# A change to a kernel

A Trainium2 kernel in raw Bass. Each change is traced through the code before it is run; then its result is given, and at the end why.

## The inputs

From the reference program:

~~~python
D_MODEL = 2048
BATCH = 1
SEQ = 256
DEPTH = 1
CHUNK = 64
D_MIX = D_MODEL
D_A = D_MIX // 2
D_B = D_MIX // 4
D_C = D_MIX - D_A - D_B
CONV_A = 3
GMLP_BLOCK = 128
HEADS_B = 4
HEAD_DIM_B = D_B // HEADS_B
CONV_C = 31
D_IN = 3 * D_A + 2 * D_B + 2 * D_C
N_EXPERTS = 32
N_GROUPS = 8
EXPERTS_PER_GROUP = N_EXPERTS // N_GROUPS
TOP_K = 2
D_EXPERT = D_MODEL // 4
MOE_BLOCK = 256
LN_EPS = 1e-5
DEEPNORM_ALPHA = (2 * DEPTH) ** 0.25
DEEPNORM_BETA = (8 * DEPTH) ** -0.25
kernel_name = "hybrid_conv_gmlp_conformer_grouped_moe_deepnorm"
_drawn_inputs = setup_inputs
def setup_inputs(seed: int = 0) -> dict:
    key = jax.random.key(seed)
    ks = jax.random.split(key, 24)
    L, D, E, F = DEPTH, D_MODEL, N_EXPERTS, D_EXPERT
    nrm = lambda k, shape, scale: jax.random.normal(k, shape, jnp.float32) * scale
    return {
        "x": nrm(ks[0], (BATCH, SEQ, D), 1.0),
        "ln_in_g": 1.0 + nrm(ks[1], (D,), 0.02),
        "ln_in_b": nrm(ks[2], (D,), 0.02),
        "w_in": nrm(ks[3], (L, D, D_IN), D ** -0.5),
        "conv_a": nrm(ks[4], (L, CONV_A, D_A), CONV_A ** -0.5),
        "gate_ws": nrm(ks[5], (L, HEADS_B, GMLP_BLOCK, GMLP_BLOCK), GMLP_BLOCK ** -0.5),
        "gate_bs": 1.0 + nrm(ks[6], (L, HEADS_B, GMLP_BLOCK), 0.1),
        "ln_v_g": 1.0 + nrm(ks[7], (L, D_B), 0.02),
        "ln_v_b": nrm(ks[8], (L, D_B), 0.02),
        "conv_c": nrm(ks[9], (L, CONV_C, D_C), CONV_C ** -0.5),
        "conv_c_b": nrm(ks[10], (L, D_C), 0.02),
        "ln_c_g": 1.0 + nrm(ks[11], (L, D_C), 0.02),
        "ln_c_b": nrm(ks[12], (L, D_C), 0.02),
        "w_out": nrm(ks[13], (L, D_MIX, D), DEEPNORM_BETA * D_MIX ** -0.5),
        "ln1_g": 1.0 + nrm(ks[14], (L, D), 0.02),
        "ln1_b": nrm(ks[15], (L, D), 0.02),
        "w_router": nrm(ks[16], (D, E), D ** -0.5),
        "b_router": nrm(ks[17], (E,), 0.01),
        "w1": nrm(ks[18], (L, E, D, F), D ** -0.5),
        "w3": nrm(ks[19], (L, E, D, F), D ** -0.5),
        "w2": nrm(ks[20], (L, E, F, D), DEEPNORM_BETA * F ** -0.5),
        "ln2_g": 1.0 + nrm(ks[21], (L, D), 0.02),
        "ln2_b": nrm(ks[22], (L, D), 0.02),
    }
def setup_inputs(seed=0):
    import zlib
    import numpy as np
    out = dict(_drawn_inputs(seed))
    spreads = {}
    factors = {'ln_v_g': 8.0,
     'ln_v_b': 14.447,
     'conv_c_b': 3.38,
     'ln_c_g': 13.762,
     'ln_c_b': 8.0,
     'ln2_g': 7.641,
     'ln2_b': 7.818}
    for name, (base, spread) in spreads.items():
        noise = np.random.default_rng([zlib.crc32(name.encode()), seed]).standard_normal(out[name].shape)
        drawn = base * np.exp(spread * noise) if base else spread * noise
        out[name] = __import__('jax').numpy.asarray(drawn.astype(out[name].dtype))
    for name, factor in factors.items():
        out[name] = (out[name] * factor).astype(out[name].dtype)
    return out
~~~

## The kernel

This version passes the check below. Parts that the changes do not touch are left out, as marked.

~~~python
from contextlib import ExitStack
import concourse.bass as bass
from concourse import mybir
P = 128
F32 = mybir.dt.float32
F32R = mybir.dt.float32r
I32 = mybir.dt.int32
ALU = mybir.AluOpType
ACT = mybir.ActivationFunctionType
AX_X = mybir.AxisListType.X
EPS = 1e-5
ALPHA = 2.0 ** 0.25
FAR = 1e30
def hybrid_layer(nc, x, ln_in_g, ln_in_b, w_in, conv_a, gate_ws, gate_bs, ln_v_g, ln_v_b,
                 conv_c, conv_c_b, ln_c_g, ln_c_b, w_out, ln1_g, ln1_b, w_router, b_router,
                 w1, w3, w2, ln2_g, ln2_b, out):
    _, SEQ, D = x.shape
    TT = SEQ // P
    KT = D // P
    TAPS_A, D_A = conv_a.shape[1:]
    TAPS_C, D_C = conv_c.shape[1:]
# ... lines 22 to 24 left out
    E = w_router.shape[1]
    FE = w1.shape[3]
    FT = FE // P
    CW = 512
    CT = CW // P
    NG, GE = 8, 4
    CAP = 64
    BLOCKS = SEQ // CAP
    PAIRS = E // 2
    NC = D // CW
    N_IN = w_in.shape[2] // CW
    N_OUT = NC
    N_MIX = N_IN + N_OUT
    STEP_UNITS = 12
    SLOTS = 8
# ... lines 40 to 47 left out
    UNITS = KT // UNIT
    U_LEN = UNIT * CW
    UNIT_FLOATS = 2 * U_LEN
# ... lines 51 to 63 left out
    with ExitStack() as ctx:
        def sb(name, shape, dt=F32):
            return ctx.enter_context(nc.sbuf_tensor(name, shape, dt))
        def sem(name):
            return ctx.enter_context(nc.semaphore(name))
# ... lines 69 to 72 left out
        slot0 = sb("slot0", [P, UNIT_FLOATS])
        area_a = sb("area_a", [P, TT, D])
        area_b = sb("area_b", [P, TT, D])
# ... lines 76 to 80 left out
        psum = ctx.enter_context(nc.psum_tensor("psum", [P, 8, CW], F32))
# ... lines 82 to 104 left out
        at = 0
# ... lines 106 to 117 left out
        ident = sb("ident", [P, P])
        ones = sb("ones", [P, P])
        mean_w = sb("mean_w", [P, P])
        before = sb("before", [P, P])
        slot_no = sb("slot_no", [P, 2 * TT, CAP])
        group_key = sb("group_key", [P, TT, NG])
        table_scratch = sb("table_scratch", [P, 2])
        fold = sb("fold", [P, E])
        b_rt = sb("b_rt", [P, E])
        stats = sb("stats", [P, TT, NC, 6])
        mv = sb("mv", [P, TT, 2])
        rstd = sb("rstd", [P, TT, 4])
        v_stats = sb("v_stats", [P, TT, 6])
        c_rstd = sb("c_rstd", [P, 2, SEQ])
        rank = sb("rank", [P, TT, (BLOCKS + 1) * E])
        gate = sb("gate", [P, TT, (BLOCKS + 1) * E])
        one_hot = sb("one_hot", [P, 2, TT, 2 * CAP])
        one_hot_t = sb("one_hot_t", [P, TT, P], F32R)
        slot_gate = sb("slot_gate", [P, 1])
        overflow = sb("overflow", [P, 1], I32)
        flat_d = area_d[:].rearrange("p k s -> p (k s)")
        y_sb = flat_d[:, 0:NC * CW].rearrange("p (b d) -> p b d", b=NC)
        y_high, y_low = (nc.alloc_sbuf_tensor_at(f"y_{name}", [P, 2, CW], F32R, offset=d_at + 4 * 2 * CW * i)
                         for i, name in enumerate(("high", "low")))
# ... lines 142 to 148 stand in the diff
        w_sums, logit_rows = (one_hot[:, 1, t, 0:2 * E].rearrange("p (r e) -> p r e", r=2) for t in range(2))
        logit_bias = one_hot[:, 0].rearrange("p t s -> p (t s)")[:, 0:TT * E]
        slots = [slot0[:], flat_g, ring[:, SLOTS - 3, :]] + [ring[:, i, :] for i in range(SLOTS - 3)]
        rows_1 = router_w[0:2 * NC, 0:CW]
        logit_part = c_rstd[:, 0, :]
        gathered = area_c[:].rearrange("p k s -> p (k s)")[:, 0:KT * P].rearrange("p (k s) -> p k s", k=KT)
        s_rt, s_g2, s_gain = sem("router_weights_loaded"), sem("ln2_rows_loaded"), sem("gain_loaded")
        s_x = [sem(f"x_loaded{t}") for t in range(TT)]
        s_small, s_ws, s_g, s_vrow, s_out = (
            sem(n) for n in ("rows_loaded", "ws_loaded", "ln_rows_loaded", "v_rows_loaded", "stored"))
        raw_loaded = [sem(f"raw_unit_loaded{i}") for i in range(UNITS)]
        s_ln, ln_turned, ln_chan_ready = sem("ln_rows_loaded_small"), sem("ln_rows_turned"), sem("ln_chan_ready")
# ... lines 161 to 167 stand in the diff
        units_done = sem("units_done")
        experts_done = sem("expert_units_done")
        drained = [sem(f"psum_drained{i}") for i in range(3)]
        extra_ready, extra_drained = sem("extra_ready"), sem("extra_drained")
        dve_step = sem("dve_step")
        var_ready, root_ready = sem("var_ready"), sem("root_ready")
        scale_ready, normed, stats_done = sem("norm_scale_ready"), sem("normed"), sem("stats_done")
# ... lines 175 to 179 left out
        x1_ready, rows_scaled = sem("scaled_x1_ready"), sem("ln1_rows_scaled")
# ... lines 181 to 189 left out
        slot_gates_ready, slot_gates_kept = sem("slot_gates_ready"), sem("slot_gates_kept")
        y_high_ready, gates_done = sem("y_high_ready"), sem("token_gates_ready")
        gather_ready, gather_drained = sem("gather_ready"), sem("gather_drained")
        silu_ready, hidden_ready = sem("silu_ready"), sem("hidden_ready")
        ht_ready, ht_drained = sem("hidden_t_ready"), sem("hidden_t_drained")
# ... lines 195 to 201 stand in the diff
        def channel_psum(n):
            return chunk_psum(n).rearrange("p b (c s) -> p (b c) s", s=SEQ)
        def spread(row):
            return row.partition_broadcast(P)
        def group_of(g, t):
            half, r = divmod(g, 2)
            rows_of = area_a[:, t, half * D // 2:(half + 1) * D // 2].rearrange("p (s k) -> p k s", s=P)
            return (area_b[:, t, g * CW:(g + 1) * CW].rearrange("p (k s) -> p k s", k=UNIT),
                    rows_of[:, r * UNIT:(r + 1) * UNIT])
        block = ctx.enter_context(nc.Block())
        @block.sync
        def _(sp):
            for t in range(TT):
                sp.dma_start(area_a[:, t, :], x[0, t * P:(t + 1) * P, :]).then_inc(s_x[t], 16)
                if t == 0:
                    for r, src in enumerate((ln_in_g, ln_in_b)):
                        sp.dma_start(ln_rows[r * KT:(r + 1) * KT, :],
                                     src.rearrange("(k p) -> k p", p=P)).then_inc(s_ln, 16)
            for u in range(N_UNITS):
                n, q = divmod(u, UNITS)
                if n < N_IN:
                    src = w_in[0][:, in_cols[n]:in_cols[n] + CW]
                else:
                    src = w_out[0][:, (n - N_IN) * CW:(n - N_IN + 1) * CW]
                if u >= UNITS:
                    sp.wait_ge(units_done, u - UNITS + 1)
                sp.dma_start(raw_unit(u), src.rearrange("(q k p) c -> q p k c", q=UNITS, p=P)[q]).then_inc(
                    raw_loaded[q], 16)
                if u == UNITS - 1:
                    sp.dma_start(area_g[:, 0, :], spread(ln_in_g)).then_inc(s_g, 16)
                    sp.dma_start(area_g[:, 1, :], spread(ln_in_b)).then_inc(s_g, 16)
            sp.wait_ge(units_done, UNITS * (N_IN + 1))
            for r, src in enumerate((ln1_g[0], ln1_b[0])):
                sp.dma_start(gain[:, r, :].rearrange("p (h k) -> p h k", h=2),
                             src.rearrange("(h p k) -> p h k", h=2, p=P)).then_inc(s_gain, 16)
            sp.wait_ge(w_sums_ready, 1)
            for r, src in enumerate((ln1_g[0], ln1_b[0])):
                sp.dma_start(rows_1[r * NC:(r + 1) * NC, :], src.rearrange("(c w) -> c w", w=CW)).then_inc(s_rows, 16)
            def load_expert_unit(m, j, pair):
                sp.dma_start(slots[m % SLOTS], half_matrix(j, pair)).then_inc(loaded[m % SLOTS], 16)
            def half_matrix(j, pair):
                part, i = divmod(j, 2)
                return (w1, w3, w2)[part // 2][0, 2 * pair + i].rearrange("(h p r) d -> h p (r d)", h=2, p=P)[part % 2]
            def unit_used(it, j):
                if j < STEP_UNITS - 2:
                    sp.wait_ge(experts_done, (STEP_UNITS - 1) * it + j // 2 * 2 + 2)
                else:
                    sp.wait_ge(y_ready, NC * it + NC)
            load_expert_unit(0, 0, 0)
            sp.wait_ge(y_b_done, 1)
            sp.wait_ge(yc_done, CT)
            load_expert_unit(1, 1, 0)
            load_expert_unit(2, 2, 0)
            sp.wait_ge(units_done, N_UNITS - 2)
            load_expert_unit(3, 3, 0)
            sp.wait_ge(units_done, N_UNITS)
# ... lines 258 to 275 stand in the diff
                with sp.Fori(1, BLOCKS) as b:
                    with sp.Fori(0, PAIRS // TWO) as i2:
                        for n in range(TWO * STEP_UNITS):
# ... lines 279 to 300 stand in the diff
            nc.gpsimd.memset(mean_w[:], 1.0 / D_C).then_inc(consts, 1)
            pool.wait_ge(consts, 1)
            nc.gpsimd.affine_select(out=ident[:], in_=ones[:], compare_op=ALU.is_equal, fill=0.0, base=0,
                                    pattern=[[-1, P]], channel_multiplier=1).then_inc(consts, 1)
            nc.gpsimd.affine_select(out=before[:], in_=ones[:], compare_op=ALU.is_gt, fill=0.0, base=0,
                                    pattern=[[1, P]], channel_multiplier=-1).then_inc(consts, 1)
            nc.gpsimd.iota(slot_no[:], pattern=[[0, 2 * TT], [1, CAP]], base=1, channel_multiplier=0,
# ... lines 308 to 314 left out
            def input_low(k):
                pool.wait_ge(in_high, TT * k + 1)
                tiles = slice(4 * k, 4 * k + 4)
                nc.gpsimd.tensor_tensor(in_part[1][:, tiles, 0:P], area_d[:, tiles, 0:P],
                                        in_part[0][:, tiles, 0:P].bitcast(F32), ALU.subtract).then_inc(in_low_pool, 1)
            input_low(0)
            for k in range(1, GROUPS):
# ... lines 322 to 333 stand in the diff
            pe.wait_ge(consts, CONSTS)
            def turn_rows(ready, t):
                for g in range(KT // 4):
                    if g % 2 == 0:
                        pe.wait_ge(ready, 2 * t + g // 2 + 1)
                    for j in range(4):
                        k = 4 * g + j
                        mm = pe.transpose(psum[:, 4 * t + g, j * P:(j + 1) * P],
                                          area_b[:, t, k * P:(k + 1) * P], ident[:])
                    mm.then_inc(extra_ready, 1)
            pe.wait_ge(s_ln, 16 * 2)
            pe.transpose(psum[:, 7, 0:2 * KT], ln_rows, ident[0:2 * KT, 0:2 * KT]).then_inc(ln_turned, 1)
            turn_rows(normed, 0)
            pe.wait_ge(ln_chan_ready, 1)
            turn_rows(normed, 1)
# ... lines 349 to 403 left out
            pe.transpose(psum[:, 6, CT * ROWS:CT * ROWS + 2 * KT], ln_rows,
                         ident[0:2 * KT, 0:2 * KT]).then_inc(extra_ready, 1)
# ... lines 406 to 439 left out
            def turn_sums(c):
# ... lines 441 to 446 left out
                for t in range(TT):
# ... lines 448 to 453 left out
                    for j in range(CT):
                        at = c * CW + j * P
# ... lines 456 to 478 left out
            def spread_rows(c):
# ... lines 480 to 483 left out
                elif c >= 2:
                    pe.wait_ge(x1_ready, c - 1)
                for r in range(2):
                    one_row = ident[0:2 * NC, r * NC + c:r * NC + c + 1].to_broadcast([2 * NC, P])
# ... lines 488 to 508 left out
            def arrived(i2, s, j):
                fills = TWO * STEP_UNITS // SLOTS
                pair = [STEP_UNITS * s + j // 2 * 2 + i for i in range(2)]
                if j % 2 == 0:
                    for n in pair:
                        pe.wait_ge(loaded[n % SLOTS], 16 * fills * i2 + 16 * (n // SLOTS + 1))
                return [slots[n % SLOTS] for n in pair]
            def combine(it, c):
                if c == 0:
                    pe.wait_ge(gt_drained, it + 1)
                    pe.wait_ge(y_drained, NC * it + 2)
                else:
                    pe.wait_ge(y_drained, NC * it + c + 1)
                    pe.wait_ge(comb_added, NC * it + c)
                for t in range(TT):
                    pe.matmul(psum[:, 4 + t, :], one_hot_t[:, t, :], y_high[:, c % 2, :], start=True, stop=False)
                    mm = pe.matmul(psum[:, 4 + t, :], one_hot_t[:, t, :], y_low[:, c % 2, :], start=False, stop=True)
                mm.then_inc(comb_ready, 1)
            def combine_last(c):
                it = PAIRS - 1
                if c == 0:
                    pe.wait_ge(gt_drained, it + 1)
                pe.wait_ge(y_drained, NC * it + c + 1)
# ... lines 532 to 540 stand in the diff
                for t in range(TT):
                    mm = pe.matmul(psum[:, 3, 0:2], one_hot[:, b, t, :], gate[:, t, bass.ds(2 * it, 2)],
                                   start=t == 0, stop=t == TT - 1)
                mm.then_inc(slot_gates_ready, 1)
            def step(i2, s, behind, ahead, first=False, last=False):
                it = TWO * i2 + s
                for j in range(2 * UNITS):
                    if j < UNITS:
                        pe.wait_ge(gather_drained, 4 * it + j + 1)
                    w = [half.rearrange("p (k f) -> p k f", f=CW) for half in arrived(i2, s, j)]
                    for k in range(UNIT):
                        kk = UNIT * (j % UNITS) + k
                        r = kk % (2 * UNIT)
                        for i in range(2):
                            mm = pe.matmul(psum[i * CAP:(i + 1) * CAP, j // UNITS, :],
                                           gathered[:, kk, i * CAP:(i + 1) * CAP], w[i][:, r, :],
                                           start=kk == 0, stop=kk == KT - 1)
                    mm.then_inc(experts_done, 1)
                    if j == 1:
# ... lines 560 to 562 left out
                        if first:
# ... lines 564 to 569 left out
                    if first and 3 <= j < 3 + NC:
# ... lines 571 to 576 left out
                for f in range(FT):
                    mm = pe.transpose(psum[:, 0, f * P:(f + 1) * P], hidden[:, f * P:(f + 1) * P], ident[:])
                mm.then_inc(ht_ready, 1)
                for t in range(TT):
                    mm = pe.transpose(psum[:, 1, t * P:(t + 1) * P], one_hot[:, s, t, :], ident[:])
                mm.then_inc(gt_ready, 1)
                pe.wait_ge(ht_drained, it + 1)
                if behind:
# ... lines 585 to 594 stand in the diff
                                           hidden_t[:, f, i * CAP:(i + 1) * CAP], w[i][:, f % 2, c, :],
                                           start=f == 0, stop=f == FT - 1)
                        if f == FT - 1:
                            mm.then_inc(y_ready, 1)
                    if f < FT - 1:
                        mm.then_inc(experts_done, 1)
            pe.wait_ge(onehot_ready, 1)
            for g in range(2):
                pe.wait_ge(normed, 2 * TT + TT * (g + 1))
# ... lines 604 to 611 stand in the diff
                pe.wait_ge(onehot_ready, PAIRS + 1)
                pe.wait_ge(ht_drained, PAIRS)
                pe.wait_ge(gt_drained, PAIRS)
                pe.wait_ge(comb_added, NC * PAIRS)
                gather(PAIRS, 0, 0)
                gather(PAIRS, 0, 1)
                with pe.Fori(PAIRS // TWO, BLOCKS * PAIRS // TWO) as i2:
                    for s in range(TWO):
                        pe.wait_ge(comb_added, NC * (TWO * i2 + s))
                        pe.wait_ge(gt_drained, TWO * i2 + s)
# ... lines 622 to 630 stand in the diff
            for r, src in enumerate((conv_c_b, ln_c_g, ln_c_b)):
                act.dma_start(rows[TAPS_C + r:TAPS_C + r + 1, :], src).then_inc(s_small, 16)
            for h in range(2):
                act.dma_start(rows[ROW_A + h * TAPS_A:ROW_A + (h + 1) * TAPS_A, :],
                              conv_a[0][:, h * CW:(h + 1) * CW]).then_inc(s_small, 16)
            act.dma_start(ws_raw[:], gate_ws[0].rearrange("h i j -> i h j")).then_inc(s_ws, 16)
            act.dma_start(b_rt[:], spread(b_router)).then_inc(s_vrow, 16)
            act.dma_start(w_rt, w_router.rearrange("(k p) e -> p k e", p=P)).then_inc(s_rt, 16)
            def root(n, t):
                act.wait_ge(var_ready, n)
                act.activation(rstd[:, t, 1], rstd[:, t, 0], ACT.Sqrt).then_inc(root_ready, 1)
            def normalise_tile(t):
                act.wait_ge(scale_ready, t + 1)
                for h in range(2):
                    cols = slice(h * D // 2, (h + 1) * D // 2)
                    act.activation(area_b[:, t, cols], area_a[:, t, cols], ACT.Identity,
                                   scale=rstd[:, t, 2:3], bias=rstd[:, t, 3:4]).then_inc(normed, 1)
            def normalise_group(g):
                for t in range(TT):
                    dst, src = group_of(g, t)
                    act.activation(dst, src, ACT.Identity,
                                   scale=rstd[:, t, 2:3], bias=rstd[:, t, 3:4]).then_inc(normed, 1)
# ... lines 653 to 659 left out
            def input_plain(g):
                t, k = divmod(4 * g, KT)
                act.wait_ge(extra_ready, g + 1)
                for j in range(4):
                    ins = act.activation(area_d[:, k + j, t * P:(t + 1) * P], psum[:, g, j * P:(j + 1) * P],
                                         ACT.Identity, scale=ln_chan[:, 0, k + j:k + j + 1],
                                         bias=ln_chan[:, 1, k + j:k + j + 1])
                ins.then_inc(h_cm_ready[1], 1)
            def input_high(g):
# ... lines 669 to 671 left out
                at = slice(k, k + 4), slice(t * P, (t + 1) * P)
                act.activation(in_part[0][:, at[0], at[1]], area_d[:, at[0], at[1]], ACT.Copy).then_inc(in_high, 1)
# ... lines 674 to 678 left out
            for r, src in enumerate((ln1_g[0], ln1_b[0])):
                act.dma_start(ln_rows[r * KT:(r + 1) * KT, :],
                              src.rearrange("(k p) -> k p", p=P)).then_inc(s_ln, 16)
# ... lines 682 to 691 left out
            def load_rows():
                act.wait_ge(h0_ready, 2 * TT)
                act.dma_start(v_rows[:, 0, :], spread(ln_v_g[0])).then_inc(s_vrow, 16)
                act.dma_start(v_rows[:, 1, :], spread(ln_v_b[0])).then_inc(s_vrow, 16)
                act.dma_start(gate_shift, spread(gate_bs[0])).then_inc(s_vrow, 16)
# ... lines 697 to 721 left out
            def silu_c():
                act.wait_ge(c_norm, 1)
                for c in range(CT):
                    act.activation(area_d[:, 12 + c, :], yc[:, c, :], ACT.Silu,
                                   scale=chan[:, c, TAPS_C + 1:TAPS_C + 2],
                                   bias=chan[:, c, TAPS_C + 2:TAPS_C + 3]).then_inc(yc_done, 1)
# ... lines 728 to 782 left out
            act.wait_ge(scale_ready, TT * 2)
            for g in range(UNITS // 2):
                normalise_group(g)
            def keep_gathered(it, groups):
                for g in groups:
                    act.wait_ge(gather_ready, 4 * it + g + 1)
                    for k in range(4 * g, 4 * g + 4):
                        ins = act.activation(gathered[:, k, :], psum[:, 2 + g % 2, k % 4 * P:(k % 4 + 1) * P],
                                             ACT.Identity, scale=gain[:, 0, k:k + 1], bias=gain[:, 1, k:k + 1])
                    ins.then_inc(gather_drained, 1)
            def keep_y_high(it, c):
                act.wait_ge(y_ready, NC * it + c + 1)
                if c >= 2:
                    act.wait_ge(comb_ready, NC * it + c - 1)
                act.activation(y_high[:, c % 2, :], psum[:, 4 + c, :], ACT.Copy).then_inc(y_high_ready, 1)
            def keep_y_last(c):
                act.wait_ge(y_ready, NC * (PAIRS - 1) + c + 1)
                act.activation(y_sb[:, c, :], psum[:, 4 + c, :], ACT.Copy).then_inc(y_drained, 1)
            def keep_slot_gates(it):
                act.wait_ge(slot_gates_ready, it + 1)
                act.activation(slot_gate[0:CAP], psum[0:CAP, 3, 0:1], ACT.Copy)
                act.activation(slot_gate[CAP:P], psum[CAP:P, 3, 1:2], ACT.Copy).then_inc(slot_gates_kept, 1)
            def step(it, behind, ahead):
# ... lines 806 to 813 left out
                act.wait_ge(experts_done, (STEP_UNITS - 1) * it + UNITS)
# ... lines 815 to 818 left out
                act.activation(hidden_t, psum[:, 0, :].rearrange("p (f s) -> p f s", f=FT),
                               ACT.Copy).then_inc(ht_drained, 1)
                act.wait_ge(gt_ready, it + 1)
                act.activation(one_hot_t[:], psum[:, 1, 0:TT * P].rearrange("p (t s) -> p t s", t=TT),
# ... lines 823 to 827 left out
            for it in range(PAIRS):
                step(it, it > 0, it < PAIRS - 1)
# ... lines 830 to 833 left out
            with act.If(more > 0):
                keep_gathered(PAIRS, (0, 1))
                with act.Fori(PAIRS, BLOCKS * PAIRS) as it:
                    step(it, False, True)
                    for c in range(NC):
                        keep_y_high(it, c)
                act.nop()
# ... lines 841 to 849 stand in the diff
            steps = [0]
            def link(ins):
                steps[0] += 1
                ins.then_inc(dve_step, 1)
                dve.wait_ge(dve_step, steps[0])
            def variance(t):
                v.tensor_scalar(rstd[:, t, 0], mv[:, t, 1], EPS, None, ALU.add).then_inc(var_ready, 1)
            def inverse_root(n, t):
                dve.wait_ge(root_ready, n)
                link(v.reciprocal(rstd[:, t, 2], rstd[:, t, 1]))
            def norm_scale(n, one):
                inverse_root(n, one)
                v.scalar_tensor_tensor(out=rstd[:, one, 3], in0=mv[:, one, 0], scalar=-1.0, in1=rstd[:, one, 2],
                                       op0=ALU.mult, op1=ALU.mult).then_inc(scale_ready, one.stop - one.start)
            def scale_shift(t, h):
                dve.wait_ge(s_g, 32)
                cols = slice(h * D // 2, (h + 1) * D // 2)
                dst = area_b[:, t, cols]
                dve.wait_ge(normed, 2 * t + h + 1)
                link(v.tensor_tensor(dst, dst, area_g[:, 0, cols], ALU.mult))
                v.tensor_tensor(dst, dst, area_g[:, 1, cols], ALU.add).then_inc(h0_ready, 1)
            for t in range(TT):
                dve.wait_ge(s_x[t], 16)
                for c in range(NC):
                    link(v.bn_stats(stats[:, t, c, :], area_a[:, t, c * CW:(c + 1) * CW]))
# ... lines 875 to 880 left out
            def input_low(q):
                tiles = slice(4 * q, 4 * q + 4)
                dve.wait_ge(in_high, TT * (q + 1))
                v.tensor_tensor(in_part[1][:, tiles, P:SEQ], area_d[:, tiles, P:SEQ],
                                in_part[0][:, tiles, P:SEQ].bitcast(F32), ALU.subtract).then_inc(in_low, 1)
            def input_plain(g):
                t, k = divmod(4 * g, KT)
                dve.wait_ge(extra_ready, g + 1)
                for j in range(4):
                    ins = v.tensor_scalar(area_d[:, k + j, t * P:(t + 1) * P],
                                          psum[:, g, j * P:(j + 1) * P], ln_chan[:, 0, k + j:k + j + 1],
                                          ln_chan[:, 1, k + j:k + j + 1], ALU.mult, ALU.add)
                ins.then_inc(h_cm_ready[0], 1)
            def low(u):
                dve.wait_ge(high_ready, u + 1)
                v.tensor_tensor(w_low[u % UNITS][:], raw_unit(u), w_high[u % SPLITS][:].bitcast(F32),
                                ALU.subtract).then_inc(low_ready, 1)
# ... lines 898 to 915 left out
            def conv_c_taps(first, end):
                for k in range(first, end):
                    for c in range(CT):
# ... lines 919 to 921 left out
                        src = glu[:, c, k:k + SEQ]
                        if k == 0:
                            ins = v.tensor_scalar(yc[:, c, :], src, tap, chan[:, c, TAPS_C:TAPS_C + 1],
                                                  ALU.mult, ALU.add)
                        else:
                            ins = v.scalar_tensor_tensor(out=yc[:, c, :], in0=src, scalar=tap, in1=yc[:, c, :],
                                                         op0=ALU.mult, op1=ALU.add)
                        ins.then_inc(conv_c_step, 1)
# ... lines 930 to 936 left out
            def v_normalise():
# ... lines 938 to 940 left out
                v.tensor_scalar(v_tm[:, 1, :], v_ps[:, 1, :], mv[:, 1, 0:1], rstd[:, 1, 2:3],
                                ALU.subtract, ALU.mult).then_inc(drained[2], 1)
# ... lines 943 to 945 left out
                v.tensor_tensor(v_tm, v_tm, v_rows[:, 1:2, :].to_broadcast([P, TT, CW]),
                                ALU.add).then_inc(vn_ready, 1)
            def gate_b():
# ... lines 949 to 951 left out
                v.tensor_tensor(work[:, :, P:SEQ], z[:, :, P:SEQ], gate_shift, ALU.add).then_inc(z_used, 1)
                dve.wait_ge(z_used, 1)
                dve.wait_ge(drained[0], 2)
                v.tensor_tensor(area_d[:, 8:12, :], work, u_cm, ALU.mult).then_inc(y_b_done, 1)
            def norm_c_difference():
# ... lines 957 to 959 left out
                v.tensor_tensor(sigm, yc, yc, ALU.mult).then_inc(c_sq, 1)
            def norm_c():
                dve.wait_ge(c_var, 1)
                v.tensor_scalar(c_rstd[:, 0, :], psum[:, 7, 0:SEQ], EPS, None, ALU.add).then_inc(c_varused, 1)
                dve.wait_ge(root_ready, 4)
                link(v.reciprocal(c_rstd[:, 0, :], c_rstd[:, 1, :]))
                v.tensor_tensor(yc, yc, c_rstd[:, 0:1, :].to_broadcast([P, CT, SEQ]), ALU.mult).then_inc(c_norm, 1)
            def router_weights():
# ... lines 968 to 973 left out
                v.tensor_reduce(w_sums[:, 1, :], w_rt.rearrange("p k e -> p e k"), AX_X,
                                ALU.add).then_inc(w_sums_ready, 1)
            def gated_input(a):
# ... lines 977 to 979 left out
                v.tensor_tensor(gated_x[:, :, PAD_A:], plain, channel_psum(n + 1), ALU.mult).then_inc(drained[2], 1)
                dve.wait_ge(drained[2], 2 + a)
                dve.wait_ge(y_b_done, 1)
            def conv_a_taps(a, begin, end):
                first = CT * TAPS_A * a
                for k in range(begin, end):
                    for c in range(CT):
# ... lines 987 to 989 left out
                        src = gated_x[:, c, k:k + SEQ]
                        if k == 0:
                            ins = v.tensor_scalar(work[:, c, :], src, tap, None, ALU.mult)
                        else:
                            ins = v.scalar_tensor_tensor(out=work[:, c, :], in0=src, scalar=tap, in1=work[:, c, :],
# ... lines 995 to 1007 left out
            def residual(n):
                cols = slice((n - N_IN) * CW, (n - N_IN + 1) * CW)
# ... lines 1010 to 1112 left out
            for t in range(TT):
                ins = v.scalar_tensor_tensor(out=small[:, t * E:(t + 1) * E], in0=psum[:, 5, t * E:(t + 1) * E],
# ... lines 1115 to 1118 left out
            ins.then_inc(logits_fixed, 1)
# ... lines 1120 to 1124 left out
            NGT = TT * NG
            for e in range(GE):
# ... lines 1127 to 1129 left out
                if e > 0:
                    ins = v.tensor_tensor(beats[:, :, e, 0:e], s4[:, :, e:e + 1].to_broadcast([P, NGT, e]),
# ... lines 1132 to 1135 left out
            scores, first, scratch = (rt_2[:, 2 * TT * E + n * NGT:2 * TT * E + (n + 1) * NGT] for n in range(3))
# ... lines 1137 to 1145 left out
            v.scalar_tensor_tensor(out=g4(picks), in0=g4(wins), scalar=GE - 2.5,
                                   in1=first.unsqueeze(2).to_broadcast([P, NGT, GE]),
                                   op0=ALU.is_ge, op1=ALU.mult).then_inc(picks_ready, 1)
# ... lines 1149 to 1158 left out
            for g in range(UNITS // 2, UNITS):
                for t in range(TT):
                    dst, src = group_of(g, t)
                    v.tensor_scalar(dst, src, rstd[:, t, 2:3], rstd[:, t, 3:4], ALU.mult, ALU.add).then_inc(
# ... lines 1163 to 1166 left out
            v.tensor_scalar(overflow[:], best[:, 0:1], float(CAP), None, ALU.is_gt).then_inc(flag_ready, 1)
# ... lines 1168 to 1170 left out
            for b in range(BLOCKS + 1):
                ins = v.tensor_tensor(gate[:, :, b * E:(b + 1) * E], t2(small),
                                      best.unsqueeze(2).to_broadcast([P, TT, E]), ALU.mult)
            ins.then_inc(gates_done, 1)
# ... lines 1175 to 1180 left out
            def hide(it):
                dve.wait_ge(silu_ready, it + 1)
                dve.wait_ge(slot_gates_kept, it + 1)
                dve.wait_ge(experts_done, (STEP_UNITS - 1) * it + 2 * UNITS)
                for h in range(2):
                    cols = slice(h * CW // 2, (h + 1) * CW // 2)
                    ins = v.scalar_tensor_tensor(out=hidden[:, cols].rearrange("p (r n) -> p n r", r=2),
# ... lines 1188 to 1191 left out
                ins.then_inc(hidden_ready, 1)
            def keep_y_low(before_it, c):
                dve.wait_ge(y_high_ready, NC * before_it + c + 1)
                v.tensor_tensor(y_low[:, c % 2, :], psum[:, 4 + c, :], y_high[:, c % 2, :].bitcast(F32),
                                ALU.subtract).then_inc(y_drained, 1)
            def add_combined(it, c, at, done):
                dve.wait_ge(comb_ready, NC * it + c + 1)
                cols = slice(c * CW, (c + 1) * CW)
                v.tensor_tensor(area_a[:, 0, cols], area_a[:, 0, cols], psum[:, at, :], ALU.add)
                v.tensor_tensor(area_a[:, 1, cols], area_a[:, 1, cols], psum[:, at + 1, :],
                                ALU.add).then_inc(comb_added, 1)
                if done:
                    dve.wait_ge(comb_added, NC * it + c + 1)
                    v.bn_stats(stats[:, 0, c, :], area_a[:, 0, cols])
                    v.bn_stats(stats[:, 1, c, :], area_a[:, 1, cols]).then_inc(stats_done, 1)
            def lows_and_adds(it, before_it, done):
# ... lines 1208 to 1213 left out
                add_combined(it, 2, 4, done)
                add_combined(it, 3, 4, done)
            def scaled_x1(c):
                dve.wait_ge(rows_spread, c + 1)
                if c < NC // 2:
                    dve.wait_ge(normed, 2 * TT + UNITS // 2 * TT)
                cols = slice(c * CW, (c + 1) * CW)
                b = 4 + 2 * (c % 2)
                for t in range(TT):
                    ins = v.scalar_tensor_tensor(out=area_a[:, t, cols], in0=area_a[:, t, cols], scalar=mv[:, t, 0:1],
                                                 in1=psum[:, b, :], op0=ALU.subtract, op1=ALU.mult)
                link(ins)
                for t in range(TT):
                    ins = v.scalar_tensor_tensor(out=area_a[:, t, cols], in0=area_a[:, t, cols],
                                                 scalar=scale1[:, t:t + 1], in1=psum[:, b + 1, :],
                                                 op0=ALU.mult, op1=ALU.add)
                ins.then_inc(x1_ready, 1)
            for it in range(PAIRS):
                if it < PAIRS - 1:
                    place_ahead(it, it % 2, it > 0)
                if it == 0:
                    for c in range(NC):
                        scaled_x1(c)
                    dve.wait_ge(x1_ready, NC)
# ... lines 1238 to 1248 stand in the diff
                    for s in range(TWO):
                        it = TWO * i2 + s
                        place_ahead(it, s, True)
                        hide(it)
# ... lines 1253 to 1272 stand in the diff
def kernel(**inputs):
    import numpy as _np
    import concourse.bacc as _bacc
    from concourse import mybir as _mybir
    from concourse.bass_utils import run_bass_kernel_spmd as _run
# ... lines 1278 to 1288 left out
~~~

## The check

Each version is built for the chip and then run in the instruction-level simulator with its race detector on. The run must end, and the outputs must be finite and agree with the reference within bounds. A version can fail by a data race, a semaphore race, a deadlock, NaN or inf, wrong values, a read of memory that it has not written, or a refusal by the build. The simulator fills memory that was never written with NaN and refuses most reads of bytes that still belong to an earlier tile. The race detector takes semaphore waits and drains, with what follows from them, as order. Queue order serves between TensorE's matmuls and transposes, except in the row-tile case below; on another engine it does not order a compute instruction's write after an earlier compute instruction's read, whatever the distance. It also counts as data races, when nothing orders them, two engines on one PSUM bank and 32-partition quadrant, reads included; two matmuls from different row tiles of one tiling mode into one bank and quadrant; and two Pool instructions in which different Q7 cores both read or both write the same 16 partitions, the cores being counted from each operand's start partition. A wait on an engine's compute instruction covers its earlier compute instructions. Most reads of SBUF or PSUM bytes last written under another tensor's name are refused, padding included.

## Change 1, to the kernel above

~~~diff
--- before.py
+++ after.py
@@ -142,7 +142,6 @@
         silu_h, hidden, hidden_2, rt_2 = (flat_d[:, n * CW:(n + 1) * CW] for n in (4, 5, 6, 7))
         hidden_t = hidden_2.rearrange("p (f s) -> p f s", f=FT)
         rt = rt_2.rearrange("p (n w) -> p n w", w=TT * E)
-        ln2_scale, ln2_shift = slot0[:, 0:D], slot0[:, D:2 * D]
         router_w = sb("router_w", [P, 2 * KT * E])
         w_rt, w_scaled = (router_w[:, n * KT * E:(n + 1) * KT * E].rearrange("p (k e) -> p k e", k=KT)
                           for n in range(2))
@@ -161,7 +160,8 @@
         h_cm_ready = [sem(f"h_channel_major_ready{i}") for i in range(2)]
         in_low_pool = sem("in_low_pool_ready")
         loaded = [sem(f"expert_half_loaded{i}") for i in range(SLOTS)]
-        s_tail = sem("last_rows_loaded")
+        s_wide, s_third = sem("last_wide_rest_loaded"), sem("last_third_chunk_rest_loaded")
+        s_tail = [sem(f"last_chunk_rows_loaded{f}") for f in range(FT)]
         high_ready, low_ready = sem("high_ready"), sem("low_ready")
         in_high, in_low = sem("in_high_ready"), sem("in_low_ready")
         consts = sem("consts_ready")
@@ -195,7 +195,7 @@
         gt_ready, gt_drained = sem("onehot_t_ready"), sem("onehot_t_drained")
         y_ready, y_drained = sem("y_ready"), sem("y_drained")
         comb_ready, comb_added = sem("combined_ready"), sem("combined_added")
-        y_out, y_out_scaled, y_out_pool = sem("y_out"), sem("y_out_scaled"), sem("y_out_pool")
+        y_out, comb_first, tail_rows = sem("y_out"), sem("last_combined_first_tile"), sem("ln2_rows_spread")
         def chunk_psum(n):
             b = 2 * (n % 3)
             return psum[:, b:b + 2, :]
@@ -258,18 +258,36 @@
             for m in range(4, SLOTS):
                 load_expert_unit(m, m, 0)
             N_HALVES = PAIRS * STEP_UNITS
-            for m in range(SLOTS, N_HALVES - 2):
+            LAST = N_HALVES - 4
+            for m in range(SLOTS, LAST):
                 unit_used((m - SLOTS) // STEP_UNITS, (m - SLOTS) % STEP_UNITS)
                 load_expert_unit(m, m % STEP_UNITS, m // STEP_UNITS)
-            unit_used(PAIRS - 1, STEP_UNITS - 1 - SLOTS)
-            for r in range(2):
-                for m in range(N_HALVES - 2, N_HALVES):
-                    at = slice(r * D, (r + 1) * D)
-                    sp.dma_start(slots[m % SLOTS][:, at], half_matrix(m % STEP_UNITS, PAIRS - 1)[:, at]).then_inc(
-                        loaded[m % SLOTS] if r == 0 else s_tail, 16)
-            def load_ln2_rows():
-                for r, src in enumerate((ln2_g[0], ln2_b[0])):
-                    sp.dma_start(slot0[:, r * D:(r + 1) * D], spread(src)).then_inc(s_g2, 16)
+                if m == 2 * STEP_UNITS:
+                    sp.wait_ge(x1_ready, NC)
+                    for r, src in enumerate((ln2_g[0], ln2_b[0])):
+                        sp.dma_start(rows_1[r * NC:(r + 1) * NC, :],
+                                     src.rearrange("(c w) -> c w", w=CW)).then_inc(s_g2, 16)
+            def w2_columns(i, h, first, end):
+                rows_of = w2[0, E - 2 + i].rearrange("(h p r) d -> h p r d", h=2, p=P)[h]
+                return rows_of[:, :, first * CW:end * CW]
+            unit_used(PAIRS - 1, (LAST - SLOTS) % STEP_UNITS)
+            for h in range(2):
+                for i in range(2):
+                    n = (LAST + i) % SLOTS
+                    sp.dma_start(slots[n].rearrange("p (h r d) -> p h r d", h=2, r=2)[:, h],
+                                 w2_columns(i, h, 0, 2)).then_inc(loaded[n] if h == 0 else s_wide, 16)
+            unit_used(PAIRS - 1, (LAST + 2 - SLOTS) % STEP_UNITS)
+            n = (LAST + 2) % SLOTS
+            for h in range(2):
+                for i in range(2):
+                    sp.dma_start(slots[n].rearrange("p (i h r d) -> p i h r d", i=2, h=2, r=2)[:, i, h],
+                                 w2_columns(i, h, 2, 3)).then_inc(loaded[n] if h + i == 0 else s_third, 16)
+            n = (LAST + 3) % SLOTS
+            for f in range(FT):
+                h, r = divmod(f, 2)
+                for i in range(2):
+                    sp.dma_start(slots[n].rearrange("p (i h r d) -> p i h r d", i=2, h=2, r=2)[:, i, h, r],
+                                 w2_columns(i, h, 3, 4)[:, r]).then_inc(loaded[n] if f + i == 0 else s_tail[f], 16)
             sp.wait_ge(flag_ready, 1)
             more = sp.value_load(overflow[0:1, 0:1], min_val=0, max_val=1)
             with sp.If(more > 0):
@@ -279,22 +297,15 @@
                             s, j = divmod(n + STEP_UNITS - SLOTS, STEP_UNITS)
                             unit_used(PAIRS * b + TWO * i2 + (s - 1), j)
                             load_expert_unit(n, n % STEP_UNITS, TWO * i2 + n // STEP_UNITS)
-                sp.wait_ge(y_ready, NC * PAIRS * BLOCKS)
-                load_ln2_rows()
                 sp.nop()
             with sp.Else():
-                unit_used(PAIRS - 1, STEP_UNITS - SLOTS)
-                load_ln2_rows()
                 sp.nop()
-            for t in range(TT):
-                for h in range(2):
-                    if 2 * t + h < 2 * TT - 1:
-                        sp.wait_ge(y_out, 2 * t + h + 1)
-                    else:
-                        sp.wait_ge(y_out_pool, 1)
-                    cols = slice(h * D // 2, (h + 1) * D // 2)
+            for c in range(NC):
+                cols = slice(c * CW, (c + 1) * CW)
+                for t in range(TT):
+                    sp.wait_ge(y_out, TT * c + t + 1)
                     sp.dma_start(out[0, t * P:(t + 1) * P, cols], area_b[:, t, cols]).then_inc(s_out, 16)
-            sp.wait_ge(s_out, 16 * 2 * TT)
+            sp.wait_ge(s_out, 16 * NC * TT)
         @block.gpsimd
         def _(pool):
             nc.gpsimd.memset(ones[:], 1.0).then_inc(consts, 1)
@@ -322,12 +333,6 @@
                 input_low(k)
             pool.wait_ge(s_rows, 16 * 2)
             nc.gpsimd.tensor_scalar(rows_1, rows_1, ALPHA, None, ALU.mult).then_inc(rows_scaled, 1)
-            pool.wait_ge(normed, 2 * TT + UNITS // 2 * TT + 1)
-            pool.wait_ge(s_g2, 16 * 2)
-            last = area_b[:, TT - 1, D // 2:]
-            nc.gpsimd.tensor_tensor(last, last, ln2_scale[:, D // 2:], ALU.mult).then_inc(y_out_scaled, 1)
-            pool.wait_ge(y_out_scaled, 1)
-            nc.gpsimd.tensor_tensor(last, last, ln2_shift[:, D // 2:], ALU.add).then_inc(y_out_pool, 1)
         CONSTS = 9
         @block.tensor
         def _(pe):
@@ -532,9 +537,42 @@
                 if c >= 2:
                     pe.wait_ge(comb_added, NC * it + c - 1)
                 for t in range(TT):
-                    mm = pe.matmul(psum[:, 2 * (c % 2) + t, :], one_hot_t[:, t, :].bitcast(F32), y_sb[:, c, :],
-                                   start=True, stop=True)
-                mm.then_inc(comb_ready, 1)
+                    pe.matmul(psum[:, 2 * (c % 2) + t, :], one_hot_t[:, t, :].bitcast(F32), y_sb[:, c, :],
+                              start=True, stop=True).then_inc(comb_first if t == 0 else comb_ready, 1)
+            def last_w2(i2, s):
+                wide = [half.rearrange("p (f c d) -> p f c d", f=FT, c=2) for half in arrived(i2, s, 2 * UNITS)]
+                pe.wait_ge(s_wide, 16 * 2)
+                for c in range(2):
+                    for f in range(FT):
+                        for i in range(2):
+                            mm = pe.matmul(psum[i * CAP:(i + 1) * CAP, 4 + c, :],
+                                           hidden_t[:, f, i * CAP:(i + 1) * CAP], wide[i][:, f, c, :],
+                                           start=f == 0, stop=f == FT - 1)
+                    mm.then_inc(y_ready, 1)
+                narrow = [both.rearrange("p (i f d) -> p i f d", i=2, f=FT)
+                          for both in arrived(i2, s, 2 * UNITS + 2)]
+                for c in range(2, NC):
+                    if c == 2:
+                        combine_last(0)
+                        pe.wait_ge(s_third, 16 * 3)
+                    for f in range(FT):
+                        if c == NC - 1:
+                            pe.wait_ge(s_tail[f], 16 if f == 0 else 16 * 2)
+                        if c == NC - 1 and f == 1:
+                            combine_last(1)
+                        if c == NC - 1 and f == FT - 1:
+                            combine_last(2)
+                        for i in range(2):
+                            mm = pe.matmul(psum[i * CAP:(i + 1) * CAP, 4 + c, :],
+                                           hidden_t[:, f, i * CAP:(i + 1) * CAP], narrow[c - 2][:, i, f, :],
+                                           start=f == 0, stop=f == FT - 1)
+                            if c == 2 and 2 * f + i < 3:
+                                mm.then_inc(experts_done, 1)
+                    mm.then_inc(y_ready, 1)
+                combine_last(NC - 1)
+            def tail_spread(b, r, c):
+                one_row = ident[0:2 * NC, r * NC + c:r * NC + c + 1].to_broadcast([2 * NC, P])
+                pe.matmul(psum[:, b, :], one_row, rows_1, start=True, stop=True).then_inc(tail_rows, 1)
             def slot_gates(it, b):
                 pe.wait_ge(gather_drained, 4 * it + 2)
                 pe.wait_ge(gates_done, 1)
@@ -585,10 +623,11 @@
                     pe.wait_ge(comb_added, NC * it)
                 if first:
                     pe.wait_ge(x1_ready, NC)
+                if last:
+                    last_w2(i2, s)
+                    return
                 for f in range(FT):
                     w = [half.rearrange("p (r c d) -> p r c d", r=2, c=NC) for half in arrived(i2, s, 2 * UNITS + f)]
-                    if last and f == FT - 1:
-                        pe.wait_ge(s_tail, 16 * 2)
                     for c in range(NC):
                         for i in range(2):
                             mm = pe.matmul(psum[i * CAP:(i + 1) * CAP, 4 + c, :],
@@ -604,8 +643,6 @@
                 gather(0, 0, g)
             for it in range(PAIRS):
                 step(it // TWO, it % TWO, it > 0, it < PAIRS - 1, it == 0, it == PAIRS - 1)
-            for c in range(NC):
-                combine_last(c)
             pe.wait_ge(flag_ready, 1)
             more = pe.value_load(overflow[0:1, 0:1], min_val=0, max_val=1)
             with pe.If(more > 0):
@@ -622,9 +659,21 @@
                         step(i2, s, False, True)
                         for c in range(NC):
                             combine(TWO * i2 + s, c)
-                pe.nop()
+                pe.wait_ge(comb_added, NC * PAIRS * BLOCKS)
             with pe.Else():
                 pe.nop()
+            pe.wait_ge(s_g2, 16 * 2)
+            pe.wait_ge(comb_added, NC * PAIRS - 1)
+            tail_spread(0, 0, 0)
+            tail_spread(1, 0, 1)
+            pe.wait_ge(y_drained, NC * PAIRS)
+            tail_spread(4, 1, 0)
+            tail_spread(5, 1, 1)
+            pe.wait_ge(comb_added, NC * PAIRS)
+            tail_spread(2, 0, 2)
+            tail_spread(6, 1, 2)
+            tail_spread(3, 0, 3)
+            tail_spread(7, 1, 3)
         @block.scalar
         def _(act):
             act.dma_start(rows[0:TAPS_C, :], conv_c[0]).then_inc(s_small, 16)
@@ -841,9 +890,6 @@
             with act.Else():
                 act.nop()
             root(5, slice(0, TT))
-            act.wait_ge(scale_ready, TT * 3)
-            act.activation(area_b[:, TT - 1, D // 2:], area_a[:, TT - 1, D // 2:], ACT.Identity,
-                           scale=rstd[:, TT - 1, 2:3], bias=rstd[:, TT - 1, 3:4]).then_inc(normed, 1)
         @block.vector
         def _(dve):
             v = nc.vector
@@ -1238,11 +1284,27 @@
                 if it > 0:
                     lows_and_adds(it - 1, it - 1, False)
                 hide(it)
-            for c in range(NC):
-                add_combined(PAIRS - 1, c, 2 * (c % 2), True)
-            dve.wait_ge(stats_done, NC)
+            def add_last(c):
+                cols = slice(c * CW, (c + 1) * CW)
+                for t in range(TT):
+                    if t == 0:
+                        dve.wait_ge(comb_first, c + 1)
+                    else:
+                        dve.wait_ge(comb_ready, NC * (PAIRS - 1) + c + 1)
+                    ins = v.tensor_tensor(area_a[:, t, cols], area_a[:, t, cols], psum[:, 2 * (c % 2) + t, :], ALU.add)
+                    if t == 0:
+                        link(ins)
+                    else:
+                        ins.then_inc(comb_added, 1)
+                        dve.wait_ge(comb_added, NC * (PAIRS - 1) + c + 1)
+                    ins = v.bn_stats(stats[:, t, c, :], area_a[:, t, cols])
+                ins.then_inc(stats_done, 1)
             more = dve.value_load(overflow[0:1, 0:1], min_val=0, max_val=1)
+            for c in range(NC - 1):
+                add_last(c)
             with dve.If(more > 0):
+                add_last(NC - 1)
+                dve.wait_ge(stats_done, NC)
                 dve.wait_ge(gt_ready, PAIRS)
                 place(PAIRS, 0)
                 with dve.Fori(PAIRS // TWO, BLOCKS * PAIRS // TWO) as i2:
@@ -1253,20 +1315,25 @@
                         lows_and_adds(it, it - 1, True)
                 dve.wait_ge(stats_done, NC * (PAIRS * (BLOCKS - 1) + 1))
             with dve.Else():
-                dve.nop()
+                add_last(NC - 1)
+                dve.wait_ge(stats_done, NC)
             for t in range(TT):
                 link(v.bn_aggr(mv[:, t, :], stats[:, t]))
             variance(slice(0, TT))
-            dve.wait_ge(s_g2, 16 * 2)
-            for m in range(2 * TT - 1):
-                t, h = divmod(m, 2)
-                cols = slice(h * D // 2, (h + 1) * D // 2)
-                link(v.scalar_tensor_tensor(out=area_b[:, t, cols], in0=area_a[:, t, cols], scalar=mv[:, t, 0:1],
-                                            in1=ln2_scale[:, cols], op0=ALU.subtract, op1=ALU.mult))
-                if m == 0:
+            for c, (g_bank, b_bank) in enumerate(((0, 4), (1, 5), (2, 6), (3, 7))):
+                cols = slice(c * CW, (c + 1) * CW)
+                dve.wait_ge(tail_rows, (1, 2, 5, 7)[c])
+                for t in range(TT):
+                    ins = v.scalar_tensor_tensor(out=area_b[:, t, cols], in0=area_a[:, t, cols], scalar=mv[:, t, 0:1],
+                                                 in1=psum[:, g_bank, :], op0=ALU.subtract, op1=ALU.mult)
+                link(ins)
+                if c == 0:
                     norm_scale(6, slice(0, TT))
-                v.scalar_tensor_tensor(out=area_b[:, t, cols], in0=area_b[:, t, cols], scalar=rstd[:, t, 2:3],
-                                       in1=ln2_shift[:, cols], op0=ALU.mult, op1=ALU.add).then_inc(y_out, 1)
+                    dve.wait_ge(scale_ready, TT * 3)
+                dve.wait_ge(tail_rows, (3, 4, 6, 8)[c])
+                for t in range(TT):
+                    v.scalar_tensor_tensor(out=area_b[:, t, cols], in0=area_b[:, t, cols], scalar=rstd[:, t, 2:3],
+                                           in1=psum[:, b_bank, :], op0=ALU.mult, op1=ALU.add).then_inc(y_out, 1)
 _INS = ["x", "ln_in_g", "ln_in_b", "w_in", "conv_a", "gate_ws", "gate_bs", "ln_v_g", "ln_v_b", "conv_c",
         "conv_c_b", "ln_c_g", "ln_c_b", "w_out", "ln1_g", "ln1_b", "w_router", "b_router", "w1", "w3", "w2",
         "ln2_g", "ln2_b"]
~~~

### Trace

1. The hunks, in order.
 - The names `ln2_scale`, `ln2_shift` go.
 - `s_tail` becomes a list of FT; `s_wide`, `s_third` are new.
 - `y_out_scaled`, `y_out_pool` give way to `comb_first`, `tail_rows`.
 - SP: the last four half units become column pieces in slots 4 to 7; the ln2 rows go to `rows_1` at m = 24; stores go per chunk and tile.
 - Pool: the tail arithmetic goes.
 - PE: `combine_last` signals per tile; `last_w2` and `tail_spread` are new; the If branch ends on a wait for `comb_added`.
 - ACT: the last normalisation goes.
 - DVE: `add_last` runs for chunks 0 to 2 before the If and for chunk 3 in both branches; the tail reads PSUM rows.

2. Do the new pieces fit their slots? PAIRS = 16 and STEP_UNITS = 12, so N_HALVES = 192 and LAST = 188, giving slots 4, 5, 6, 7. A slot holds 4096 floats: the wide view is 4 x 2 x 512 = 4096 and the narrow one is 2 x 4 x 512 = 4096. The DMA's (h r) with row h*256 + 2p + r equals f = 2h + r, the split that `half_matrix` gave. The layouts agree.

3. Are slots reused too early? `unit_used(15, 180 % 12 = 0)` waits for 165 + 2, after units 180 and 181; `unit_used(15, 2)` waits for 165 + 4, after 182 and 183. Both previous users are finished.

4. Do the arrival counts match? With TWO = 2, `arrived(7, 1, 8)` takes n = 20, 21, slots 4, 5, at 16*3*7 + 16*3 = 384; slot 4 is loaded for m = 4, 12, ..., 188, which is 24 times, 384. The remainder goes to `s_wide` (two DMAs, wait 32), `s_third` (three, wait 48) and `s_tail[f]` (one for f = 0, else two). Each wait needs the full sum, so no partial mixture of increments satisfies it, in line with the Trainium skill's DMA page on sixteen separate completions.

5. Does the experts count survive? The last step used to add 8 + 3. Now `if c == 2 and 2 * f + i < 3` adds 3 after the eight, so 11 per step stands. In the overflow pass n = 4 waits for 165 + 10, signalled after every wide matmul on PE.

6. Is `rows_1` free at m = 24? `unit_used(1, 4)` puts SP in step 1, and `sp.wait_ge(x1_ready, NC)` follows DVE's reads of the spread rows, so PE has read the ln1 rows. PE's `pe.wait_ge(s_g2, 16 * 2)` precedes `tail_spread`. Left-out users of `router_w` in later steps cannot be seen; none is printed.

7. Do the interleaved combines clash in PSUM? `combine_last(0)` uses banks 0, 1 after `gt_drained`, and `last_w2` accumulates in 4 to 7. `combine_last(1)` uses banks 2, 3 between f = 0 and f = 1 of bank 7; a start clears bits only in its own bank, as the Trainium skill's PSUM page says. `combine_last(2)` waits for `comb_added` 61, `combine_last(3)` for 62. DVE reads bank 0 on `comb_first` while PE writes bank 1, a different bank. No clash.

8. Can `combine_last(2)` starve? It needs `y_drained` 63, hence `y_ready` 63, which the end of c = 2 gives, and `comb_added` 61, which `add_last(0)` gives from `comb_first` 1 and `comb_ready` 61. These come earlier on PE's queue. It proceeds.

9. Are the `tail_rows` numbers right? PE's order of banks is 0, 1, 4, 5, 2, 6, 3, 7. DVE waits 1, 2, 5, 7 for banks 0, 1, 2, 3 and 3, 4, 6, 8 for banks 4, 5, 6, 7: exact. Banks 0, 1 follow `comb_added` 63, banks 4, 5 follow `y_drained` 64, the rest `comb_added` 64. Each DVE op has one PSUM input.

10. Does `link` tolerate its new place? Its body is `steps[0] += 1`, `ins.then_inc(dve_step, 1)`, `dve.wait_ge(dve_step, steps[0])`. `steps[0]` is a Python counter, raised when the code is built, while `dve_step` rises only when the instruction runs. `add_last` calls `link(ins)` for t = 0. Let the counter be N after `add_last` of chunks 0, 1, 2.
 - Under `with dve.If(more > 0):`, `add_last(NC - 1)` builds a wait for N + 1.
 - Under `with dve.Else():`, `add_last(NC - 1)` builds a wait for at least N + 2, as the build visits both bodies.
 Only one body runs.

11. The Else path, with no overflow: `dve_step` is N. The chunk 3, t = 0 add raises it to N + 1, and the next wait asks for N + 2 or more. The only printed increment of `dve_step` is in `link`, which sits behind that same wait on the same engine. DVE stops for good, `comb_added` stays at 63, PE waits for 64 before `tail_spread(2, 0, 2)`, and SP waits for `y_out`.

12. The If path: chunk 3 passes at N + 1. Even if the overflow body adds no links, the first `link(v.bn_aggr(...))` afterwards is numbered N + 3 while it raises the semaphore to N + 2. That path hangs as well, later. So which branch the inputs choose does not matter.

13. Could the old code have had the same imbalance? The old Else held `dve.nop()` alone, and the printed part of the old If has no direct `link`; the bodies of `place` and its relatives are left out, but they cannot lower the Else count. The imbalance is new.

14. The remaining places. `scale_ready` reaches 2*TT + TT = 6, as `TT * 3` asks. `area_b` is rewritten after `tail_rows`, which covers PE's gathers. The loss of the Pool and ACT tail leaves no printed waiter behind. None of these fails before the DVE wait.

15. Weighing: one fault was found, certain on every schedule: a build-time step count raised in both branches of a runtime If, against a semaphore raised in one. No race, value fault or refusal was found ahead of it. The forecast is that DVE waits for ever on `dve_step` at chunk 3.

Verdict before the run: it deadlocks (chance of passing: 3 in 100).

### Result

The version deadlocked.

~~~text
DeadlockException: Deadlock detected!
simulate(): machine quiescent with 25 timeline(s) still parked — deadlock:
  Core 0: DVE waits for an instruction of its own.
  The program has branches, so an instruction said to be still to come may never run.
  Core 0: DVE is stuck at I-9057 (BNStats, kernel.py:1300): dve_step (Sem146) is 73 and must be >= 74. DVE I-9064 (BNStatsAggregate, kernel.py:1321) would add 1, but comes 4 instructions after this wait, on the same engine; 6 more instructions would add to it.
  Core 0: PE is stuck at I-6719 (Matm
~~~

## Trying a fix

Steps 10 and 11 found this: DVE's `BNStats` wait finds `dve_step` at 73 and wants 74, so N is 72 and the If body numbered one link. The Else body must start from the same count N; PE's line is cut.

~~~diff
--- before.py
+++ after.py
@@ -1303,4 +1303,5 @@
             for c in range(NC - 1):
                 add_last(c)
+            linked = steps[0]
             with dve.If(more > 0):
                 add_last(NC - 1)
@@ -1316,4 +1317,5 @@
                 dve.wait_ge(stats_done, NC * (PAIRS * (BLOCKS - 1) + 1))
             with dve.Else():
+                steps[0] = linked
                 add_last(NC - 1)
                 dve.wait_ge(stats_done, NC)
~~~

Both bodies now build their chunk 3 link as 73, and the first `bn_aggr` link is 74 on either path. The reported 74 shows that the If body numbered only one link, so the branches leave equal counts. The new tail, its PSUM banks and the stores have not run to the end yet and could hide a race, but their counts agree in the printed code. Chance of passing: 88 in 100.

The patched version passed the check.

The run confirms that the Else path now ends with outputs within bounds; nothing was run on a chip. The patch cures the fault: each body numbers its chunk 3 link from the same count, and the links after the branch fit both. It adds no wait and gives up no part of the change. The reported 74 belongs to the Else body, so that run took the Else path. No run of the overflow path is shown, and for that path the patch rests on the equal counts alone.

## Why change 1 failed

The deciding rule comes from the code of `link`: a wait's target taken from a Python counter is fixed when the code is built, in both bodies of a runtime If, while the semaphore rises only in the body that runs. Before the change the Else body held only `dve.nop()`, and all four chunks were added ahead of the If without `link`. A chip would hang as well, since the semaphore wait can never be met.

The trace in hindsight. Steps 10 and 11 decided it. Step 11's "N + 2 or more" is settled as exactly N + 2, so the left-out overflow body numbers no link of its own. Step 12, on the If path, was not run; its arithmetic follows from `link` with that count. Step 6 rested partly on left-out users of `router_w`, and step 13 on the left-out body of `place`; the count bears out step 13's conclusion. The patched version keeps all that steps 2 to 9 cleared, and its run on the Else path met no fault there.

To carry over. When a helper that counts its calls at build time is moved into the branches of a runtime If, compare, for each path, the target built into every later wait on that semaphore with the increments that the path has executed by then.
